# A change to a kernel

A Trainium2 kernel in Tile. Each change is traced through the code before it is run; then its result is given, and at the end why.

## The inputs

From the reference program:

~~~python
D_MODEL = 1024
BATCH = 1
SEQ = 512
DEPTH = 1
DEC_BATCH = 8
DEC_SEQ = 4
PAST_LEN = 4096
PAGE_SIZE = 128
D_CONV = D_MODEL
CONV_K = 31
D_RNN = 5 * D_MODEL // 4
RNN_HEADS = 16
RNN_HEAD_DIM = D_RNN // RNN_HEADS
RNN_CONV_K = 4
RG_C = 8.0
D_FF = 4 * D_MODEL
D_PLE = 256
LN_EPS = 1e-5
DN_ALPHA = (2.0 * DEPTH) ** 0.25
DN_BETA = (8.0 * DEPTH) ** -0.25
OFF_A_VAL = 0
OFF_A_GATE = OFF_A_VAL + D_CONV
OFF_B_X = OFF_A_GATE + D_CONV
OFF_B_GATE = OFF_B_X + D_RNN
OFF_G_A = OFF_B_GATE + D_RNN
OFF_G_B = OFF_G_A + D_MODEL
D_IN = OFF_G_B + D_MODEL
kernel_name = 'conformer_rglru_hybrid_step'
~~~

The reference program's inputs, by name, type and shape:

~~~text
x_prompt: float32 [1, 512, 1024]
x_sample: float32 [8, 4, 1024]
state_conv_a: float32 [1, 8, 30, 1024]
state_conv_b: float32 [1, 8, 3, 1280]
state_h: float32 [1, 8, 1280]
p_prompt: float32 [1, 1, 512, 256]
p_sample: float32 [1, 8, 4, 256]
w_in: float32 [1, 1024, 6656]
w_dw_a: float32 [1, 31, 1024]
b_dw_a: float32 [1, 1024]
ln_a_g: float32 [1, 1024]
ln_a_b: float32 [1, 1024]
w_proj_a: float32 [1, 1024, 1024]
w_dw_b: float32 [1, 4, 1280]
b_dw_b: float32 [1, 1280]
w_rg_a: float32 [1, 16, 80, 80]
b_rg_a: float32 [1, 16, 80]
w_rg_x: float32 [1, 16, 80, 80]
b_rg_x: float32 [1, 16, 80]
rg_lam: float32 [1, 1280]
w_proj_b: float32 [1, 1280, 1024]
w_out: float32 [1, 1024, 1024]
ln1_g: float32 [1, 1024]
ln1_b: float32 [1, 1024]
w_ff1: float32 [1, 1024, 4096]
w_ff2: float32 [1, 4096, 1024]
w_ple_gate: float32 [1, 1024, 1024]
w_ple_proj: float32 [1, 256, 1024]
ln2_g: float32 [1, 1024]
ln2_b: float32 [1, 1024]
~~~

## The kernel

This version passes the check below. Parts that the changes do not touch are left out, as marked.

~~~python
import heapq
from contextlib import ExitStack
import concourse.bass as bass
import concourse.tile as tile
from concourse import mybir
from concourse.masks import make_identity
from concourse._compat import with_exitstack
F32 = mybir.dt.float32
F32R = mybir.dt.float32r
AF = mybir.ActivationFunctionType
OP = mybir.AluOpType
AX = mybir.AxisListType
P = 128
SEQ, NB, NS = 512, 8, 4
T = SEQ + NB * NS
D, DR, DFF, DPLE = 1024, 1280, 4096, 256
HEADS, HD = 16, 80
CK, RK = 31, 4
# ... lines 19 to 40 stand in the diff
    ppool = ctx.enter_context(tc.tile_pool(name="psum", bufs=1, space=bass.MemoryType.PSUM))
    def act(name, dt=F32):
        return apool.tile([P, T], dt, tag="act", name=name)
    def mm_psum(name):
        return ppool.tile([P, 1024], F32, tag="mm", name=name, bufs=3)
    def misc_psum(name):
        return ppool.tile([P, 512], F32, tag="misc", name=name, bufs=2)
    def tok(ps):
        return ps[:, PB:PB + T]
    def tokh(ps, h):
        o, n = HALVES[h]
        return ps[:, PB + o:PB + o + n]
# ... lines 53 to 59 stand in the diff
    eps_t = cpool.tile([P, 1], F32, name="eps_t")
    G.memset(eps_t, EPS)
    ones_f = cpool.tile([P, P], F32, name="ones_f")
    G.memset(ones_f, 1.0 / D)
    S.activation(ones, ones_f, AF.Copy)
    specs = []
    def w_spec(w, row0, nk, col0, ncol):
        src = w[row0:row0 + nk * P, col0:col0 + ncol].rearrange("(k p) m -> p k m", p=P)
        def load(raw):
# ... lines 69 to 72 left out
    KT_BASE = (0, 256, 640, 0, 384)
    def rg_spec(w, g, part):
        kts = (0, 1, 2) if part == 0 else (3, 4)
        used = sum(KT_N[k] for k in kts) * P
        def load(raw):
            G.memset(raw[:, :used], 0.0)
            for hh in range(8):
                lo_r, hi_r = hh * HD, hh * HD + HD
                for kt in kts:
                    a, b = max(lo_r, kt * P), min(hi_r, kt * P + P)
                    if a >= b:
                        continue
                    c0 = KT_BASE[kt] + hh * HD - KT_M0[kt] * P
# ... lines 86 to 146 stand in the diff
            nk = min(4, nkt - k0)
# ... lines 148 to 157 stand in the diff
        nch = nkt // 4
        for h in range(2):
            for j in range(4):
                if h == 0 and j % 2 == 0:
                    for _ in range(nch):
                        chunks.append(next_chunk())
                ps = mm_psum(f"psq{state['next']}_{h}_{j}")
# ... lines 165 to 170 stand in the diff
                if between is not None:
                    between(h, j)
    def split_act(src, name, hi_eng=None, lo_eng=None):
        hi, lo = act(name + "h", F32R), act(name + "l", F32R)
        S.activation(hi, src, AF.Copy)
        (lo_eng or V).tensor_sub(lo, src, hi.bitcast(F32))
        return hi, lo
    w_in = I["w_in"][0]
    for p in range(4):
        plan(w_in, D, 1024 + 256 * p, 1)
        plan(w_in, D, 256 * p, 1)
    plan(w_in, D, 2048, 3)
    plan(w_in, D, 3328, 3)
    def plan_rg(g):
# ... lines 185 to 198 stand in the diff
    plan(I["w_ple_gate"][0], D, 0, 4)
    ff_order = [(1, 0), (1, 1), (2, 0), (1, 2), (2, 1), (1, 3), (2, 2), (2, 3)]
    for kind, q in ff_order:
        if kind == 1:
            plan(I["w_ff1"][0], D, 1024 * q, 4)
# ... lines 204 to 210 left out
    def load_x(half):
        for t in range(5):
            s = act(f"xst{t}_{half}")
            src = xp[P * t:P * t + P] if t < 4 else xs
            nr = P if t < 4 else NB * NS
            nc.sync.dma_start(s[:nr, :512], src[:, 512 * half:512 * half + 512])
            xst[t, half] = s
    def transpose_in(srcs, name):
        ps = mm_psum(name)
        for t, (s, nr) in enumerate(srcs):
            nc.tensor.transpose(ps[:, PB + P * t:PB + P * t + nr], s, ident[:nr, :nr])
        return ps
    x = []
    def transpose_x(half):
        for ct in range(4 * half, 4 * half + 4):
            o = P * (ct % 4)
            ps = transpose_in([(xst[t, half][:(P if t < 4 else 32), o:o + P], P if t < 4 else 32)
# ... lines 228 to 238 stand in the diff
    ctx_a = [apool.tile([P, 2, NB, CK - 1 + NS], F32, tag="act", name=f"ctx_a{j}") for j in range(4)]
    NR_ = RK + 4 + NB + NB * (RK - 1)
    par_r = cpool.tile([P, 10, NR_], F32, name="par_r")
    ctx_b = cpool.tile([P, 10, NB, RK - 1 + NS], F32, name="ctx_b")
    c2 = cpool.tile([P, 10], F32, name="c2")
    nc4 = cpool.tile([P, 10], F32, name="nc4")
    ag = cpool.tile([P, 8], F32, name="ag")
    ab = cpool.tile([P, 8], F32, name="ab")
    hl = cpool.tile([P, 10, 32], F32, name="hl")
    def A(name, ct):
        j = CK + names_a.index(name)
        return par_a[:, ct, j:j + 1]
# ... lines 251 to 281 left out
        ps = misc_psum("ppa")
        for ct in range(8):
# ... lines 284 to 286 left out
        ps = misc_psum("ppr")
        for ct in range(10):
# ... lines 289 to 304 left out
    def param_math():
        lam = par_r[:, :, RK + 3]
        def small(n):
            return cpool.tile([P, 10], F32, name=n)
# ... lines 309 to 311 left out
        S.activation(e, al, AF.Exp, scale=-1.0)
        V.tensor_scalar(d, e, 2.0, None, op0=OP.add)
# ... lines 314 to 317 left out
        for k in (15, 13, 11, 9, 7, 5, 3, 1):
            V.tensor_mul(s, s, z2)
            V.tensor_scalar(s, s, 1.0 / k, None, op0=OP.add)
        V.tensor_mul(s, s, z)
        V.tensor_scalar(nl, nl, 0.0, None, op0=OP.max)
        V.scalar_tensor_tensor(s, s, 2.0, nl, op0=OP.mult, op1=OP.add)
        V.tensor_scalar(c2, s, 4.0, None, op0=OP.mult)
        V.tensor_scalar(nc4, s, -8.0, None, op0=OP.mult)
# ... lines 326 to 337 stand in the diff
            S.activation(cols(self.s2[0], h), cols(self.total, h), AF.Copy)
            V.tensor_sub(cols(self.s2[1], h), cols(self.total, h), cols(self.s2[0], h).bitcast(F32))
        def _mm(self, pair_, h, nm):
            ps = misc_psum(self.n + nm + str(h))
            o, n = HALVES[h]
            for i in range(2):
                nc.tensor.matmul(ps[:, :n], ones, cols(pair_[i], h), start=i == 0, stop=i == 1)
            return ps[:, :n]
        def mean_mm(self, h):
            self.mu[h] = self._mm(self.s2, h, "mu")
        def center(self, h, ct):
            if self.v is None:
                self.v = act(self.n + "v")
            d = cols(self.t[ct], h)
            V.tensor_sub(d, d, self.mu[h])
# ... lines 353 to 361 stand in the diff
        def var_mm(self, h):
            ps = self._mm(self.s2, h, "va")
            S.activation(cols(self.v, h), ps, AF.Sqrt, bias=eps_t)
            V.reciprocal(cols(self.v, h), cols(self.v, h))
        def norm(self, h, ct, eng=None):
            d = cols(self.t[ct], h)
            (eng or V).tensor_mul(d, d, cols(self.v, h))
    sg, u, ca = [None] * 8, [None] * 8, [None] * 8
    sum_a = [None]
    out_a = {}
    def evac_gate_a(mt, ps, h):
        sg[mt] = act(f"sg{mt}")
        S.activation(sg[mt], tok(ps), AF.Sigmoid)
    def evac_val_a(mt, ps, h):
        u[mt] = act(f"u{mt}")
        V.tensor_mul(u[mt], tok(ps), sg[mt])
        sg[mt] = None
        for c in range(2):
# ... lines 380 to 386 stand in the diff
        prod = {}
        def first():
            ca[ct] = act(f"ca{ct}")
            S.activation(ca[ct][:, :SEQ], u[ct][:, :SEQ], AF.Identity, scale=wk(CK - 1), bias=A("b_dw_a", ct))
        def tap(k):
            s = CK - 1 - k
            V.scalar_tensor_tensor(ca[ct][:, s:SEQ], u[ct][:, :SEQ - s], wk(k), ca[ct][:, s:SEQ],
                                   op0=OP.mult, op1=OP.add)
        def products():
            for t in range(NS):
                if t % 2 == 0:
                    prod[t // 2] = apool.tile([P, NB, 2, CK], F32, tag="act", name=f"prod{ct}_{t}")
                G.tensor_mul(prod[t // 2][:, :, t % 2, :], ctx_a[ct // 2][:, ct % 2, :, t:t + CK],
                             par_a[:, ct, 0:CK].unsqueeze(1).to_broadcast([P, NB, CK]))
        def reduce():
            c = ca[ct][:, SEQ:]
            cv = c.rearrange("p (b t) -> p b t", t=NS)
            for t in range(2):
                V.tensor_reduce(cv[:, :, 2 * t:2 * t + 2], prod[t], op=OP.add, axis=AX.X)
            V.tensor_scalar(c, c, A("b_dw_a", ct), None, op0=OP.add)
        def last():
            if ct == 0:
                sum_a[0] = act("sum_a")
# ... lines 410 to 424 stand in the diff
    def state_a():
        for q in range(4):
            nc.sync.dma_start(blocks(O[2][0, 0], q, 8), st_u[32 * q + 2:32 * q + 32, 0])
            for b in range(NB):
                nc.sync.dma_start(blocks(O[5][0, b, CK - 1 - NS:, :], q, 8),
# ... lines 430 to 443 stand in the diff
        bx[mt] = act(f"bx{mt}")
        S.activation(bx[mt], tok(ps), AF.Copy)
        G.tensor_copy(ctx_b[:, mt, :, RK - 1:], bx[mt][:, SEQ:].rearrange("p (b t) -> p b t", t=NS))
# ... lines 447 to 479 stand in the diff
            nc.sync.dma_start(blocks(rows, q, 10), st_b[32 * q + 3:32 * q + 27])
    for p in range(3):
        pair(x, 2 * p, evac_bx)
    def evac_bgate(mt, ps, h):
        gate[mt] = act(f"gate{mt}")
# ... lines 485 to 491 stand in the diff
        def prod(mt, w, isx):
            ps = mm_psum(f"rg{g}_{mt}_{isx}")
            kts = [k for k in range(5) if KT_M0[k] <= mt < KT_M0[k] + KT_N[k]]
            for k in kts:
                c0 = KT_BASE[k] + (mt - KT_M0[k]) * P
                mm(ps, w[0 if k < 3 else 1], c0, cbs[b0 + k], k == kts[0], k == kts[-1])
            ct = b0 + mt
            if not isx:
                th[ct] = act(f"th{ct}")
                S.activation(th[ct], tok(ps), AF.Sigmoid, bias=R("b_rg_a", ct))
            else:
# ... lines 503 to 509 stand in the diff
            S.activation(aa[ct], th[ct], AF.Exp, scale=nc4[:, ct:ct + 1])
            S.activation(th[ct], th[ct], AF.Tanh, scale=c2[:, ct:ct + 1])
        def roots(mt):
# ... lines 513 to 538 stand in the diff
            wx.append(next_chunk())
            for mt in mts:
                prod(mt, wa, 0)
                prod(mt, wx, 1)
# ... lines 543 to 594 stand in the diff
        S.activation(sb[mt], tok(ps), AF.Sigmoid)
    for p in range(4):
# ... lines 597 to 624 stand in the diff
    res = [None] * 8
    sum1 = act("sum1")
    def evac_out(mt, ps, h):
        hs = (0, 1) if h is None else (h,)
        if res[mt] is None:
            res[mt] = act(f"res{mt}")
        for hh in hs if h is not None else (None,):
            r = res[mt] if hh is None else cols(res[mt], hh)
            pp_ = tok(ps) if hh is None else tokh(ps, hh)
            xh = x[mt][0] if hh is None else cols(x[mt][0], hh)
            xl = x[mt][1] if hh is None else cols(x[mt][1], hh)
            st = sum1 if hh is None else cols(sum1, hh)
            V.scalar_tensor_tensor(r, xh.bitcast(F32), ALPHA, pp_, op0=OP.mult, op1=OP.add)
            V.scalar_tensor_tensor(r, xl.bitcast(F32), ALPHA, r, op0=OP.mult, op1=OP.add)
            if mt == 0:
# ... lines 640 to 648 stand in the diff
        s = act(f"pst{t}")
# ... lines 650 to 715 stand in the diff
    res = pp = None
    hid = {}
    def evac_ff1(q):
        hid[q] = [None] * 8
        def f(mt, ps, h):
            t = act(f"ff{q}_{mt}")
            S.activation(t, tok(ps), AF.Relu)
# ... lines 723 to 798 stand in the diff
        "w_ple_gate", "w_ple_proj", "ln2_g", "ln2_b"]
_OUTS = [(1, 512, 1024), (8, 4, 1024), (1, 1, 30, 1024), (1, 1, 3, 1280), (1, 1, 1280),
         (1, 8, 30, 1024), (1, 8, 3, 1280), (1, 8, 1280)]
def kernel(**inputs):
    import numpy as _np
# ... lines 804 to 816 left out
~~~

## The check

Each version is built for the chip and then run in the instruction-level simulator with its race detector on. The run must end, and the outputs must be finite and agree with the reference within bounds. A version can fail by a data race, a semaphore race, a deadlock, NaN or inf, wrong values, a read of memory that it has not written, or a refusal by the build. The simulator fills memory that was never written with NaN and refuses most reads of bytes that still belong to an earlier tile. Tile gives a tile its slot at its first write; tiles of one tag take their slots in the order in which the code first writes them, while other ready work may be reordered; a deadlock over slots is found when the kernel is built.

## Change 1, to the kernel above

~~~diff
--- before.py
+++ after.py
@@ -19,22 +19,36 @@
 EPS = 1e-5
 ALPHA = 2.0 ** 0.25
 PB = 256
-HALVES = ((0, 256), (256, 288))
-MANUAL = ("Activation",)
+HALVES = ((256, 288), (0, 256))
 SLOTS = 68
+RAW_BUFS = 3
+SPLIT_BUFS = 5
 LOAD_AHEAD = 4
-SPLIT_AHEAD = 2
-SPLIT_BUFS = 5
-CONV_RATE = 5.0
-CB_DELAY = 2
-HB_AT = (41, 51)
-LNA_AT = 57
-HP = 0
+HI_AHEAD = 3
+LO_AHEAD = 2
+LEAD = 0.5
+CONV_FIRST = 10.0
+CONV_STEP = 6.4
+LNA = 57
+HB_AT = (40.0, 48.0)
+HB_STEP = (2.0, 1.0)
+class Timed:
+    def __init__(self, eng):
+        self.eng, self.t = eng, 0.0
+    def __getattr__(self, name):
+        fn = getattr(self.eng, name)
+        def call(out, *args, **kw):
+            n = 1
+            for d in (args[0] if name == "tensor_reduce" else out).shape[1:]:
+                n *= d
+            rate = {"reciprocal": 6.4, "tensor_copy": 0.55, "tensor_scalar": 0.6, "memset": 0.3}.get(name, 1.04)
+            self.t += (0.02 if name == "memset" else 0.09) + n * rate / 1000.0
+            return fn(out, *args, **kw)
+        return call
 @with_exitstack
 def tile_hybrid_step(ctx: ExitStack, tc: tile.TileContext, I, O):
     nc = tc.nc
-    if MANUAL:
-        ctx.enter_context(tc.manual_schedule(engines={getattr(mybir.EngineType, e) for e in MANUAL}))
+    ctx.enter_context(tc.manual_schedule())
     cpool = ctx.enter_context(tc.tile_pool(name="const", bufs=1))
     apool = ctx.enter_context(tc.tile_pool(name="act", bufs=SLOTS))
     wpool = ctx.enter_context(tc.tile_pool(name="wts", bufs=1))
@@ -53,7 +67,8 @@
     def cols(t, h):
         o, n = HALVES[h]
         return t[:, o:o + n]
-    V, S, G = nc.vector, nc.scalar, nc.gpsimd
+    V, S, G = Timed(nc.vector), nc.scalar, nc.gpsimd
+    pe = {"t": 0.0}
     ident = cpool.tile([P, P], F32, name="ident")
     make_identity(nc, ident)
     ones = cpool.tile([P, P], F32R, name="ones")
@@ -86,61 +101,81 @@
                     nc.sync.dma_start(raw[a - kt * P:b - kt * P, c0:c0 + HD],
                                       w[g * 8 + hh, a - lo_r:b - lo_r, :])
         specs.append((load, used))
-    raws, splits = {}, {}
-    state = {"next": 0, "loaded": 0, "split": 0, "done": 0}
-    def lo_engine(i):
-        return V
-    def load_raw(j):
-        raws[j] = wpool.tile([P, 1024], F32, tag="raw", name=f"raw{j}", bufs=3)
+    raws, his, splits = {}, {}, {}
+    state = {"next": 0, "loaded": 0, "hi": 0, "lo": 0, "done": 0}
+    def load_raw():
+        j = state["loaded"]
+        raws[j] = wpool.tile([P, 1024], F32, tag="raw", name=f"raw{j}", bufs=RAW_BUFS)
         specs[j][0](raws[j])
         state["loaded"] += 1
-    def split_raw(j):
+    def split_hi():
+        j = state["hi"]
         n = specs[j][1]
-        hi = wpool.tile([P, 1024], F32R, tag="hi", name=f"hi{j}", bufs=SPLIT_BUFS)
+        his[j] = wpool.tile([P, 1024], F32R, tag="hi", name=f"hi{j}", bufs=SPLIT_BUFS)
+        S.activation(his[j][:, :n], raws[j][:, :n], AF.Copy)
+        state["hi"] += 1
+    def split_lo():
+        j = state["lo"]
+        n = specs[j][1]
         lo = wpool.tile([P, 1024], F32R, tag="lo", name=f"lo{j}", bufs=SPLIT_BUFS)
-        S.activation(hi[:, :n], raws[j][:, :n], AF.Copy)
-        lo_engine(j).tensor_sub(lo[:, :n], raws[j][:, :n], hi[:, :n].bitcast(F32))
+        hi, raw = his.pop(j), raws.pop(j)
+        V.tensor_sub(lo[:, :n], raw[:, :n], hi[:, :n].bitcast(F32))
         splits[j] = (hi, lo)
-        del raws[j]
-        state["split"] += 1
+        state["lo"] += 1
     def advance(i):
-        with tc.high_priority(HP):
-            while state["loaded"] < min(len(specs), i + LOAD_AHEAD + 1):
-                load_raw(state["loaded"])
-            while state["split"] < min(len(specs), i + SPLIT_AHEAD + 1, state["done"] + SPLIT_BUFS):
-                split_raw(state["split"])
+        n = len(specs)
+        while state["loaded"] < min(n, i + LOAD_AHEAD + 1):
+            load_raw()
+        while state["hi"] < min(n, i + HI_AHEAD + 1, state["done"] + SPLIT_BUFS):
+            split_hi()
+        while state["lo"] < min(state["hi"], i + LO_AHEAD + 1):
+            split_lo()
     def next_chunk():
         i = state["next"]
         state["next"] += 1
+        need(i)
         advance(i)
         return splits.pop(i)
     def done(n=1):
         state["done"] += n
         advance(state["next"] - 1)
     beside = []
-    def at(chunk, fn):
-        heapq.heappush(beside, (chunk, len(order), fn))
-        order.append(None)
-    order = []
-    def now():
-        return state["next"] - 1
-    def after(delay, fn):
-        at(now() + delay, fn)
-    def run_beside(upto=None):
-        while beside and beside[0][0] <= (now() if upto is None else upto):
-            heapq.heappop(beside)[2]()
+    count = [0]
+    def put(deadline, ready, fn):
+        heapq.heappush(beside, (deadline, count[0], pe["t"] + ready, fn))
+        count[0] += 1
+    def chain(deadline, ready, fns):
+        for f in fns:
+            put(deadline, ready, f)
+    def pop(ok):
+        for i, it in enumerate(sorted(beside)):
+            if ok(it):
+                beside.remove(it)
+                heapq.heapify(beside)
+                it[3]()
+                return True
+        return False
+    def need(chunk):
+        while pop(lambda it: it[0] <= chunk):
+            pass
+    def fill(lead=None):
+        while V.t < pe["t"] + (LEAD if lead is None else lead):
+            if not pop(lambda it: it[2] <= pe["t"]):
+                V.t = pe["t"]
+                return
     def mm(ps, w, c0, a, start, stop, halves=(0, 1)):
         passes = ((w[0], a[0]), (w[0], a[1]), (w[1], a[0]))
         for pi, (ww, aa) in enumerate(passes):
             for h in halves:
                 nc.tensor.matmul(tokh(ps, h), ww[:, c0:c0 + P], cols(aa, h),
                                  start=start and pi == 0, stop=stop and pi == 2)
+                pe["t"] += HALVES[h][1] / 2400.0
     def plan(w, rows, col0, npair):
         for p in range(npair):
             for r in range(0, rows, 4 * P):
                 w_spec(w, r, min(4, (rows - r) // P), col0 + 256 * p, 256)
-    def pair(acts, mt0, evac):
-        nkt = len(acts)
+    def pair(acts, mt0, evac, between=None, nkt=None):
+        nkt = nkt or len(acts)
         pss = [mm_psum(f"ps{state['next']}_{j}") for j in range(2)]
         for k0 in range(0, nkt, 4):
             w = next_chunk()
@@ -148,10 +183,12 @@
             for j in range(2):
                 for k in range(nk):
                     mm(pss[j], w, k * 256 + j * P, acts[k0 + k], k0 + k == 0, k0 + k == nkt - 1)
+                fill()
                 if k0 + nk == nkt:
                     evac(mt0 + j, pss[j], None)
             state["done"] += 1
-            run_beside()
+            if between is not None and k0 == 0:
+                between()
     def quad_halves(acts, mt0, evac, between=None):
         nkt = len(acts)
         chunks = []
@@ -165,6 +202,7 @@
                 for k in range(nkt):
                     mm(ps, chunks[(j // 2) * nch + k // 4], (k % 4) * 256 + (j % 2) * P, acts[k],
                        k == 0, k == nkt - 1, halves=(h,))
+                fill()
                 evac(mt0 + j, ps, h)
                 if h == 1 and j % 2:
                     done(nch)
@@ -185,14 +223,17 @@
         for part in range(2):
             rg_spec(I["w_rg_a"][0], g, part)
             rg_spec(I["w_rg_x"][0], g, part)
+    RG_AT = [len(specs)]
     plan_rg(0)
     plan(w_in, D, 2048 + 768, 2)
     plan(w_in, D, 3328 + 768, 2)
+    RG_AT.append(len(specs))
     plan_rg(1)
     plan(w_in, D, 5632, 4)
     plan(I["w_proj_b"][0], DR, 0, 4)
     plan(w_in, D, 4608, 4)
     plan(I["w_proj_a"][0], D, 0, 4)
+    OUT_AT = len(specs)
     plan(I["w_out"][0], D, 0, 4)
     for j in range(2):
         w_spec(I["w_ple_proj"][0], 0, 2, 512 * j, 512)
@@ -228,11 +269,9 @@
                                for t in range(5)], f"xt{ct}")
             x.append(split_act(tok(ps), f"x{ct}"))
     load_x(0)
-    load_raw(0)
+    load_raw()
     load_x(1)
     transpose_x(0)
-    split_raw(0)
-    transpose_x(1)
     names_a = ("b_dw_a", "ln_a_g", "ln_a_b", "ln1_g", "ln1_b", "ln2_g", "ln2_b")
     NA = CK + len(names_a)
     par_a = cpool.tile([P, 8, NA], F32, name="par_a")
@@ -326,12 +365,12 @@
         V.tensor_scalar(ag, par_a[:, :, CK + 3], ALPHA, None, op0=OP.mult)
         V.tensor_scalar(ab, par_a[:, :, CK + 4], ALPHA, None, op0=OP.mult)
     class Norm:
-        def __init__(self, name, tiles, total, sq_sum_eng=None):
+        def __init__(self, name, tiles, total):
             self.n, self.t, self.total = name, tiles, total
             self.mu, self.rs = {}, {}
             self.v = None
             self.s2 = None
-            self.sq = None
+            self.sq = {}
         def mean_prep(self, h):
             if self.s2 is None:
                 self.s2 = (act(self.n + "sh", F32R), act(self.n + "sl", F32R))
@@ -353,9 +392,12 @@
             if ct == 0:
                 S.activation(cols(self.v, h), d, AF.Square)
             else:
-                sq = act(f"{self.n}sq{ct}_{h}")
-                S.activation(cols(sq, h), d, AF.Square)
-                V.tensor_add(cols(self.v, h), cols(self.v, h), cols(sq, h))
+                if (ct, "sq") not in self.sq:
+                    self.sq[ct, "sq"] = act(f"{self.n}sq{ct}")
+                S.activation(cols(self.sq[ct, "sq"], h), d, AF.Square)
+        def add_sq(self, h, ct):
+            if ct:
+                V.tensor_add(cols(self.v, h), cols(self.v, h), cols(self.sq[ct, "sq"], h))
         def var_prep(self, h):
             S.activation(cols(self.s2[0], h), cols(self.v, h), AF.Copy)
             V.tensor_sub(cols(self.s2[1], h), cols(self.v, h), cols(self.s2[0], h).bitcast(F32))
@@ -380,7 +422,6 @@
             V.transpose(st_u[:, c, mt, :], u[mt][:, SEQ - 32 + 32 * c:SEQ + 32 * c])
         G.tensor_copy(ctx_a[mt // 2][:, mt % 2, :, CK - 1:], u[mt][:, SEQ:].rearrange("p (b t) -> p b t", t=NS))
         queue_conv_a(mt)
-    conv = {"t": 0}
     def queue_conv_a(ct):
         def wk(k):
             return par_a[:, ct, k:k + 1]
@@ -410,15 +451,10 @@
                 V.tensor_copy(sum_a[0], ca[ct])
             else:
                 G.tensor_add(sum_a[0], sum_a[0], ca[ct])
-        t = max(now() + 1, conv["t"])
-        at(t, first)
-        at(t, products)
-        for k in range(CK - 1):
-            at(t, lambda k=k: tap(k))
-            t += 1.0 / CONV_RATE
-        at(t, reduce)
-        at(t, last)
-        conv["t"] = t
+        t = CONV_FIRST + CONV_STEP * ct
+        put(t, 3.0, first)
+        put(t, 3.0, products)
+        chain(t, 6.0, [lambda k=k: tap(k) for k in range(CK - 1)] + [reduce, last])
     st_u = apool.tile([P, 2, 8, 32], F32, tag="act", name="st_u")
     def blocks(w, q, nt):
         return w.rearrange("r (c k i) -> r c k i", k=4, i=32)[:, :, q, :]
@@ -430,14 +466,16 @@
                                   st_u[32 * q + NS * b:32 * q + NS * b + NS, 1])
     load_params()
     for p in range(4):
-        pair(x, 2 * p, evac_gate_a)
+        pair(x, 2 * p, evac_gate_a, between=(lambda: transpose_x(1)) if p == 0 else None, nkt=8)
         if p == 0:
             transpose_params()
             param_math()
             transpose_states()
         pair(x, 2 * p, evac_val_a)
-    state_a()
-    nc.sync.dma_start(O[5][0, :, 0:CK - 1 - NS, :], I["state_conv_a"][0, :, NS:CK - 1, :])
+    def state_ctx():
+        nc.sync.dma_start(O[5][0, :, 0:CK - 1 - NS, :], I["state_conv_a"][0, :, NS:CK - 1, :])
+    put(20, 8.0, state_a)
+    put(30, 40.0, state_ctx)
     bx, cb, cbs, gate, hb = [None] * 10, [None] * 10, [None] * 10, [None] * 10, [None] * 10
     stb = {}
     def evac_bx(mt, ps, h):
@@ -447,33 +485,41 @@
         G.tensor_copy(tb[:, mt, 0:3], bx[mt][:, SEQ - 3:SEQ])
         G.tensor_copy(tb[:, mt, 3:27].rearrange("p (b t) -> p b t", t=3),
                       bx[mt][:, SEQ:].rearrange("p (b t) -> p b t", t=NS)[:, :, 1:])
-        for step in range(3):
-            conv_b(mt, step)
-        after(CB_DELAY, lambda: conv_b(mt, 3))
+        conv_b(mt, 0)
+        dl = RG_AT[mt // 5] - (4 if mt % 5 < 3 else 2) - (2 if mt < 5 else 0)
+        chain(dl, 2.5, [lambda k=k: conv_tap_b(mt, k) for k in range(RK - 1)] + [lambda: conv_b(mt, 2)]
+              + [lambda: put(dl + 2, 1.5, lambda: split_cb(mt))])
+    def split_cb(ct):
+        hi = act(f"cb{ct}h", F32R)
+        S.activation(hi, cb[ct], AF.Copy)
+        def rest():
+            lo = act(f"cb{ct}l", F32R)
+            V.tensor_sub(lo, cb[ct], hi.bitcast(F32))
+            cbs[ct] = (hi, lo)
+        put(RG_AT[ct // 5] - 1, 1.0, rest)
+    def conv_tap_b(ct, k):
+        s = RK - 1 - k
+        V.scalar_tensor_tensor(cb[ct][:, s:SEQ], bx[ct][:, :SEQ - s], par_r[:, ct, k:k + 1], cb[ct][:, s:SEQ],
+                               op0=OP.mult, op1=OP.add)
     def conv_b(ct, step):
         def wk(k):
             return par_r[:, ct, k:k + 1]
         if step == 0:
             cb[ct] = act(f"cb{ct}")
             S.activation(cb[ct][:, :SEQ], bx[ct][:, :SEQ], AF.Identity, scale=wk(RK - 1), bias=R("b_dw_b", ct))
-        elif step == 1:
-            for k in range(RK - 1):
-                s = RK - 1 - k
-                V.scalar_tensor_tensor(cb[ct][:, s:SEQ], bx[ct][:, :SEQ - s], wk(k), cb[ct][:, s:SEQ],
-                                       op0=OP.mult, op1=OP.add)
         elif step == 2:
             c = cb[ct][:, SEQ:].rearrange("p (b t) -> p b t", t=NS)
             V.tensor_scalar(c, ctx_b[:, ct, :, 0:NS], wk(0), R("b_dw_b", ct), op0=OP.mult, op1=OP.add)
             for k in range(1, RK):
                 V.scalar_tensor_tensor(c, ctx_b[:, ct, :, k:k + NS], wk(k), c, op0=OP.mult, op1=OP.add)
-        else:
-            cbs[ct] = split_act(cb[ct], f"cb{ct}")
     tb = apool.tile([P, 10, 32], F32, tag="act", name="tb")
     st_b = apool.tile([P, 10, 32], F32, tag="act", name="st_b")
     G.memset(tb, 0.0)
     G.memset(hl, 0.0)
     def state_b():
         V.transpose(st_b.rearrange("p a b -> p (a b)"), tb.rearrange("p a b -> p (a b)"))
+        put(99, 6.0, store_b)
+    def store_b():
         rows = O[6][0].rearrange("b r d -> (b r) d")
         for q in range(4):
             nc.sync.dma_start(blocks(O[3][0, 0], q, 10), st_b[32 * q:32 * q + 3])
@@ -485,7 +531,6 @@
         S.activation(gate[mt], tok(ps), AF.Gelu_apprx_tanh)
     for p in range(3):
         pair(x, 2 * p, evac_bgate)
-    run_beside(now() + CB_DELAY)
     th, sq, aa, gg = ([None] * 10 for _ in range(4))
     def rg_group(g):
         b0 = 5 * g
@@ -503,7 +548,7 @@
                 gg[ct] = act(f"gg{ct}")
                 S.activation(gg[ct], tok(ps), AF.Sigmoid, bias=R("b_rg_x", ct))
                 G.tensor_mul(gg[ct], gg[ct], cb[ct])
-                cb[ct] = None
+            fill()
         def decay_act(mt):
             ct = b0 + mt
             aa[ct] = act(f"aa{ct}")
@@ -513,26 +558,33 @@
             ct = b0 + mt
             sq[ct] = act(f"sq{ct}")
             S.activation(sq[ct], th[ct], AF.Sqrt)
-        def decay(mt):
-            V.scalar_tensor_tensor(aa[b0 + mt], aa[b0 + mt], 1.0, th[b0 + mt], op0=OP.add, op1=OP.mult)
-        def scan(mt):
+        def finish(ct, dl):
+            hi = act(f"hb{ct}h", F32R)
+            S.activation(hi, gate[ct], AF.Copy)
+            def rest():
+                lo = act(f"hb{ct}l", F32R)
+                V.tensor_sub(lo, gate[ct], hi.bitcast(F32))
+                hb[ct] = (hi, lo)
+            put(dl, 1.0, rest)
+        def scan(mt, dl):
             ct = b0 + mt
-            V.scalar_tensor_tensor(sq[ct], aa[ct], -2.0, sq[ct], op0=OP.add, op1=OP.mult)
-            V.memset(sq[ct][:, 0:1], -1.0)
-            V.scalar_tensor_tensor(gg[ct], gg[ct], -1.0, sq[ct], op0=OP.mult, op1=OP.mult)
-            V.tensor_scalar(aa[ct], aa[ct], -1.0, 1.0, op0=OP.mult, op1=OP.add)
             t8 = cpool.tile([P, NB], F32, tag="t8", name=f"t8_{ct}", bufs=2)
             a0 = aa[ct][:, SEQ::NS]
-            V.tensor_mul(t8, a0, par_r[:, ct, RK + 4:RK + 12])
-            V.tensor_add(gg[ct][:, SEQ::NS], gg[ct][:, SEQ::NS], t8)
-            V.memset(a0, 0.0)
-            V.tensor_tensor_scan(sq[ct], aa[ct], gg[ct], 0.0, op0=OP.mult, op1=OP.add)
-            G.tensor_copy(hl[:, ct, 0:9], sq[ct][:, SEQ - 1::NS])
-            G.tensor_mul(gate[ct], gate[ct], sq[ct])
-            th[ct] = sq[ct] = aa[ct] = gg[ct] = None
-        def finish(mt):
-            ct = b0 + mt
-            hb[ct] = split_act(gate[ct], f"hb{ct}")
+            def last():
+                V.tensor_tensor_scan(sq[ct], aa[ct], gg[ct], 0.0, op0=OP.mult, op1=OP.add)
+                G.tensor_copy(hl[:, ct, 0:9], sq[ct][:, SEQ - 1::NS])
+                G.tensor_mul(gate[ct], gate[ct], sq[ct])
+                put(dl, 3.0, lambda: finish(ct, dl))
+            return [
+                lambda: V.scalar_tensor_tensor(aa[ct], aa[ct], 1.0, th[ct], op0=OP.add, op1=OP.mult),
+                lambda: V.scalar_tensor_tensor(sq[ct], aa[ct], -2.0, sq[ct], op0=OP.add, op1=OP.mult),
+                lambda: V.memset(sq[ct][:, 0:1], -1.0),
+                lambda: V.tensor_scalar(aa[ct], aa[ct], -1.0, 1.0, op0=OP.mult, op1=OP.add),
+                lambda: V.scalar_tensor_tensor(gg[ct], gg[ct], -1.0, sq[ct], op0=OP.mult, op1=OP.mult),
+                lambda: V.tensor_mul(t8, a0, par_r[:, ct, RK + 4:RK + 12]),
+                lambda: V.tensor_add(gg[ct][:, SEQ::NS], gg[ct][:, SEQ::NS], t8),
+                lambda: V.memset(a0, 0.0),
+                last]
         wa, wx = [], []
         for part, mts in ((0, (0, 1)), (1, (2, 3, 4))):
             wa.append(next_chunk())
@@ -543,52 +595,46 @@
                 if mt == 3:
                     done(2)
                 elif mt == 4:
-                    state["done"] += 2
-                run_beside()
+                    done(2)
         for mt in range(5):
             decay_act(mt)
         for mt in range(5):
             roots(mt)
         for mt in range(5):
-            decay(mt)
-            scan(mt)
-            at(HB_AT[g], lambda mt=mt: finish(mt))
+            dl = HB_AT[g] + mt * HB_STEP[g]
+            chain(dl, 11.0 + 0.5 * mt, scan(mt, dl))
     rg_group(0)
     for p in range(3, 5):
         pair(x, 2 * p, evac_bx)
-    state_b()
+    put(36, 6.0, state_b)
     for p in range(3, 5):
         pair(x, 2 * p, evac_bgate)
-    run_beside(now() + CB_DELAY)
     rg_group(1)
     lna = Norm("lna", ca, None)
     cas = [None] * 8
-    def silu(ct):
+    def lna_center():
+        lna.total = None
+        seq = [(h, ct) for ct in range(8) for h in range(2)]
+        for i, (h, ct) in enumerate(seq):
+            put(LNA + 1 + 0.3 * i, 1.5, lambda h=h, ct=ct: lna.center(h, ct))
+            if i:
+                put(LNA + 1.2 + 0.3 * i, 1.5, lambda h=seq[i - 1][0], ct=seq[i - 1][1]: lna.add_sq(h, ct))
+        put(LNA + 6, 1.5, lambda: lna.add_sq(1, 7))
+    def lna_out(ct):
+        V.tensor_mul(ca[ct], ca[ct], lna.v)
         y, s = act(f"lay{ct}"), act(f"las{ct}")
         S.activation(y, ca[ct], AF.Identity, scale=A("ln_a_g", ct), bias=A("ln_a_b", ct))
         S.activation(s, y, AF.Sigmoid)
         G.tensor_mul(y, y, s)
-        cas[ct] = split_act(y, f"cas{ct}")
-    def lna_mean():
-        lna.total = sum_a[0]
-        for h in range(2):
-            lna.mean_prep(h)
-            lna.mean_mm(h)
-    def lna_var():
-        for h in range(2):
-            lna.var_prep(h)
-            lna.var_mm(h)
-    def lna_out(ct):
-        for h in range(2):
-            lna.norm(h, ct)
-        silu(ct)
-    at(LNA_AT, lna_mean)
-    for ct in range(8):
-        for h in range(2):
-            at(LNA_AT + 1 + ct * 0.4, lambda h=h, ct=ct: lna.center(h, ct))
-    at(LNA_AT + 5, lna_var)
-    for ct in range(8):
-        at(LNA_AT + 6 + ct * 0.7, lambda ct=ct: lna_out(ct))
+        def hi_part():
+            hi = act(f"cas{ct}h", F32R)
+            S.activation(hi, y, AF.Copy)
+            def rest():
+                lo = act(f"cas{ct}l", F32R)
+                V.tensor_sub(lo, y, hi.bitcast(F32))
+                cas[ct] = (hi, lo)
+            put(LNA + 14.9, 1.5, rest)
+        put(LNA + 14.5, 3.5, hi_part)
     sb = [None] * 8
     def evac_gb(mt, ps, h):
         sb[mt] = act(f"sb{mt}")
@@ -597,28 +643,55 @@
         pair(x, 2 * p, evac_gb)
     def evac_projb(mt, ps, h):
         V.tensor_mul(sb[mt], tok(ps), sb[mt])
-    for p in range(4):
-        pair(hb, 2 * p, evac_projb)
-        if p == 0:
-            st_h = apool.tile([P, 10, 32], F32, tag="act", name="st_h")
-            V.transpose(st_h.rearrange("p a b -> p (a b)"), hl.rearrange("p a b -> p (a b)"))
+    def state_h():
+        st_h = apool.tile([P, 10, 32], F32, tag="act", name="st_h")
+        V.transpose(st_h.rearrange("p a b -> p (a b)"), hl.rearrange("p a b -> p (a b)"))
+        def store():
             for q in range(4):
                 nc.sync.dma_start(blocks(O[4][0], q, 10), st_h[32 * q:32 * q + 1])
                 nc.sync.dma_start(blocks(O[7][0], q, 10), st_h[32 * q + 1:32 * q + 9])
-    hb = [None] * 10
+        put(99, 5.0, store)
+    put(60, 10.0, state_h)
+    for p in range(4):
+        pair(hb, 2 * p, evac_projb, nkt=10)
+        if p == 1:
+            need(LNA)
+            lna.total = sum_a[0]
+            for h in range(2):
+                lna.mean_prep(h)
+        if p == 2:
+            for h in range(2):
+                lna.mean_mm(h)
+            lna_center()
+    hb = None
     sa = [None] * 8
     def evac_ga(mt, ps, h):
         sa[mt] = act(f"sa{mt}")
         S.activation(sa[mt], tok(ps), AF.Sigmoid)
-    for p in range(4):
+    pair(x, 0, evac_ga)
+    need(LNA + 8)
+    for h in range(2):
+        lna.var_prep(h)
+    pair(x, 2, evac_ga)
+    for h in range(2):
+        lna.var_mm(h)
+    for ct in range(8):
+        put(LNA + 10 + 0.6 * ct, 5.0, lambda ct=ct: lna_out(ct))
+    for p in range(2, 4):
         pair(x, 2 * p, evac_ga)
-    run_beside(now())
     mix = [None] * 8
     def evac_proja(mt, ps, h):
         V.tensor_mul(sa[mt], tok(ps), sa[mt])
         G.tensor_add(sa[mt], sa[mt], sb[mt])
-        mix[mt] = split_act(sa[mt], f"mix{mt}")
-        sa[mt] = sb[mt] = None
+        def hi_part():
+            hi = act(f"mix{mt}h", F32R)
+            S.activation(hi, sa[mt], AF.Copy)
+            def rest():
+                lo = act(f"mix{mt}l", F32R)
+                V.tensor_sub(lo, sa[mt], hi.bitcast(F32))
+                mix[mt] = (hi, lo)
+            put(OUT_AT + mt // 4 - 0.5, 0.6, rest)
+        put(OUT_AT + mt // 4 - 0.7, 1.5, hi_part)
     for p in range(4):
         pair(cas, 2 * p, evac_proja)
     cas = ca = None
@@ -640,9 +713,7 @@
                 G.tensor_copy(st, r)
             else:
                 V.tensor_add(st, st, r)
-    for p in range(2):
-        pair(mix, 2 * p, evac_out)
-    pst = []
+    pst, pin = [], []
     ppr = I["p_prompt"][0, 0]
     psm = I["p_sample"][0].rearrange("b t d -> (b t) d")
     for t in range(5):
@@ -650,66 +721,75 @@
         nr = P if t < 4 else 32
         nc.sync.dma_start(s[:nr, :DPLE], ppr[P * t:P * t + P] if t < 4 else psm)
         pst.append(s)
+    pair(mix, 0, evac_out, nkt=8)
+    pair(mix, 2, evac_out)
+    for ct in range(2):
+        ps = transpose_in([(pst[t][:(P if t < 4 else 32), P * ct:P * ct + P], P if t < 4 else 32)
+                           for t in range(5)], f"pt{ct}")
+        pin.append(split_act(tok(ps), f"p{ct}"))
     ln1 = Norm("ln1", res, sum1)
-    pin = []
+    x1 = [(act(f"x1h{c}", F32R), act(f"x1l{c}", F32R)) for c in range(8)]
+    def center(n, h, cts):
+        for ct in cts:
+            n.center(h, ct)
+            if ct:
+                n.add_sq(h, ct - 1)
+        if cts[-1] == 7:
+            n.add_sq(h, 7)
     def between1(h, j):
         if h == 0 and j == 3:
             ln1.mean_prep(0)
         if h == 1 and j == 0:
             ln1.mean_mm(0)
+            center(ln1, 0, range(0, 3))
         if h == 1 and j == 1:
-            for ct in range(8):
-                ln1.center(0, ct)
+            center(ln1, 0, range(3, 6))
+        if h == 1 and j == 2:
+            center(ln1, 0, range(6, 8))
             ln1.var_prep(0)
     quad_halves(mix, 4, evac_out, between1)
     ln1.var_mm(0)
     ln1.mean_prep(1)
-    for ct in range(2):
-        ps = transpose_in([(pst[t][:(P if t < 4 else 32), P * ct:P * ct + P], P if t < 4 else 32)
-                           for t in range(5)], f"pt{ct}")
-        pin.append(split_act(tok(ps), f"p{ct}"))
-    pst = None
-    ln1.mean_mm(1)
-    x = mix = None
-    x1 = [(act(f"x1h{c}", F32R), act(f"x1l{c}", F32R)) for c in range(8)]
-    acc = [act(f"acc{c}") for c in range(8)]
-    def finish1(h, ct):
-        ln1.norm(h, ct)
-        r = cols(res[ct], h)
-        S.activation(cols(acc[ct], h), r, AF.Identity, scale=ag[:, ct:ct + 1], bias=ab[:, ct:ct + 1])
-        V.tensor_scalar(r, r, A("ln1_g", ct), A("ln1_b", ct), op0=OP.mult, op1=OP.add)
-        S.activation(cols(x1[ct][0], h), r, AF.Copy)
-        V.tensor_sub(cols(x1[ct][1], h), r, cols(x1[ct][0], h).bitcast(F32))
-    for ct in range(8):
-        finish1(0, ct)
+    def finish1(h):
+        def lo(ct):
+            V.tensor_sub(cols(x1[ct][1], h), cols(res[ct], h), cols(x1[ct][0], h).bitcast(F32))
+        for ct in range(8):
+            ln1.norm(h, ct)
+            r = cols(res[ct], h)
+            S.activation(r, r, AF.Identity, scale=A("ln1_g", ct), bias=A("ln1_b", ct))
+            S.activation(cols(x1[ct][0], h), r, AF.Copy)
+            if ct > 1:
+                lo(ct - 2)
+        lo(6)
+        lo(7)
     pp = [None] * 8
-    def evac_pp(mt, ps):
-        pp[mt] = act(f"pp{mt}")
-        S.activation(pp[mt], tok(ps), AF.Copy)
     for j in range(2):
         w = next_chunk()
         for c in range(4):
             ps = mm_psum(f"pps{j}_{c}")
             for k in range(2):
                 mm(ps, w, k * 512 + c * P, pin[k], k == 0, k == 1)
-            evac_pp(4 * j + c, ps)
-        state["done"] += 1
-    pin = None
-    for ct in range(8):
-        ln1.center(1, ct)
-    ln1.var_prep(1)
+            if j == 0 and c == 0:
+                finish1(0)
+                ln1.mean_mm(1)
+            if j == 0 and c == 2:
+                center(ln1, 1, range(8))
+                ln1.var_prep(1)
+            pp[4 * j + c] = act(f"pp{4 * j + c}")
+            S.activation(pp[4 * j + c], tok(ps), AF.Copy)
+        done()
+    acc = [act(f"acc{c}") for c in range(8)]
     def evac_ple(mt, ps, h):
-        hs = (0, 1) if h is None else (h,)
-        t = act(f"pg{mt}_{h}")
         sel = (lambda q: q) if h is None else (lambda q: cols(q, h))
-        S.activation(sel(t), tok(ps) if h is None else tokh(ps, h), AF.Sigmoid)
-        G.tensor_mul(sel(t), sel(t), sel(pp[mt]))
-        G.tensor_add(sel(acc[mt]), sel(acc[mt]), sel(t))
+        a = sel(acc[mt])
+        S.activation(a, tok(ps) if h is None else tokh(ps, h), AF.Sigmoid)
+        V.tensor_mul(a, a, sel(pp[mt]))
+        for part in x1[mt]:
+            V.scalar_tensor_tensor(a, sel(part).bitcast(F32), ALPHA, a, op0=OP.mult, op1=OP.add)
     def between2(h, j):
         if h == 0 and j == 0:
             ln1.var_mm(1)
-            for ct in range(8):
-                finish1(1, ct)
+            finish1(1)
     quad_halves(x1, 0, evac_ple, between2)
     for p in range(2, 4):
         pair(x1, 2 * p, evac_ple)
@@ -723,76 +803,81 @@
             S.activation(t, t, AF.Square)
             hid[q][mt] = split_act(t, f"hid{q}_{mt}")
         return f
-    sum2 = act("sum2")
-    def evac_ff2(last):
-        def f(mt, ps, h):
-            sel = (lambda q: q) if h is None else (lambda q: cols(q, h))
-            V.tensor_add(sel(acc[mt]), sel(acc[mt]), tok(ps) if h is None else tokh(ps, h))
-            if last:
-                if mt == 0:
-                    G.tensor_copy(sum2, acc[0])
-                else:
-                    V.tensor_add(sel(sum2), sel(sum2), sel(acc[mt]))
-        return f
-    ln2 = Norm("ln2", acc, sum2)
+    def evac_ff2(mt, ps, h):
+        a = acc[mt] if h is None else cols(acc[mt], h)
+        V.tensor_add(a, a, tok(ps) if h is None else tokh(ps, h))
+    yp = O[0][0]
+    ys = O[1].rearrange("b t d -> (b t) d")
+    rows = {}
+    stats = {}
+    def turn(ps, t, cts, c0):
+        nr = P if t < 4 else 32
+        for ct in cts:
+            nc.tensor.transpose(ps[:nr, c0 + P * (ct % 4):c0 + P * (ct % 4) + P],
+                                acc[ct][:, P * t:P * t + nr], ident)
+        return ps[:nr, c0:c0 + 512]
+    def row_stats(t, j, ps):
+        nr = P if t < 4 else 32
+        if t not in stats:
+            stats[t] = (cpool.tile([P, 2, 6], F32, tag="bn", name=f"bn{t}", bufs=3),
+                        cpool.tile([P, 2], F32, tag="mv", name=f"mv{t}", bufs=3))
+        V.bn_stats(stats[t][0][:nr, j, :], ps)
+    def row_scale(t):
+        nr = P if t < 4 else 32
+        bn, mv = stats[t]
+        V.bn_aggr(mv[:nr], bn[:nr])
+        S.activation(mv[:nr, 1:2], mv[:nr, 1:2], AF.Sqrt, bias=eps_t[:nr])
+        V.reciprocal(mv[:nr, 1:2], mv[:nr, 1:2])
+    def row_out(t, j, ps):
+        nr = P if t < 4 else 32
+        mv = stats[t][1]
+        c = slice(512 * j, 512 * j + 512)
+        y = act(f"y{t}_{j}")[:nr, :512]
+        V.scalar_tensor_tensor(y, ps, mv[:nr, 0:1], rows["g"][:nr, c], op0=OP.subtract, op1=OP.mult)
+        V.scalar_tensor_tensor(y, y, mv[:nr, 1:2], rows["b"][:nr, c], op0=OP.mult, op1=OP.add)
+        nc.sync.dma_start((yp[P * t:P * t + P] if t < 4 else ys)[:, c], y)
+    def tile_out(t):
+        ps = mm_psum(f"yo{t}")
+        parts = [turn(ps, t, range(4 * j, 4 * j + 4), 512 * j) for j in range(2)]
+        for j in range(2):
+            row_stats(t, j, parts[j])
+        row_scale(t)
+        for j in range(2):
+            row_out(t, j, parts[j])
+    early = {}
     def between3(h, j):
-        if h == 0 and j == 3:
-            ln2.mean_prep(0)
-        if h == 1 and j == 0:
-            ln2.mean_mm(0)
-        if h == 1 and j == 1:
-            for ct in range(8):
-                ln2.center(0, ct)
-            ln2.var_prep(0)
-        if h == 1 and j == 3:
-            ln2.mean_prep(1)
+        if h == 0 and j == 0:
+            for nm in ("g", "b"):
+                rows[nm] = wpool.tile([P, D], F32, tag="raw", name=f"rows_{nm}", bufs=RAW_BUFS)
+                nc.sync.dma_start(rows[nm], I["ln2_" + nm].to_broadcast([P, D]))
+        if h == 0 and j == 2:
+            for t in (0, 1):
+                early[t] = turn(misc_psum(f"ye{t}"), t, range(4), 0)
+        if h == 1 and j < 3:
+            tile_out((4, 2, 3)[j])
     for kind, q in ff_order:
         if kind == 1:
             e = evac_ff1(q)
             for p in range(4):
                 pair(x1, 2 * p, e)
         elif q < 3:
-            e = evac_ff2(False)
             for p in range(4):
-                pair(hid[q], 2 * p, e)
+                pair(hid[q], 2 * p, evac_ff2)
             hid[q] = None
         else:
-            e = evac_ff2(True)
             for p in range(2):
-                pair(hid[q], 2 * p, e)
-            quad_halves(hid[q], 4, e, between3)
-    def finish2(h):
-        for ct in range(8):
-            ln2.norm(h, ct)
-            r = cols(acc[ct], h)
-            S.activation(r, r, AF.Identity, scale=A("ln2_g", ct), bias=A("ln2_b", ct))
-    yp = O[0][0]
-    ys = O[1].rearrange("b t d -> (b t) d")
-    def store(t):
-        nr = P if t < 4 else 32
-        ps = mm_psum(f"yo{t}")
-        for ct in range(8):
-            nc.tensor.transpose(ps[:nr, P * ct:P * ct + P], acc[ct][:, P * t:P * t + nr], ident)
-        for j in range(2):
-            s = act(f"yst{t}_{j}")
-            if j == 0:
-                S.activation(s[:nr, :512], ps[:nr, :512], AF.Copy)
-            else:
-                V.tensor_copy(s[:nr, :512], ps[:nr, 512:])
-            dst = yp[P * t:P * t + P] if t < 4 else ys
-            nc.sync.dma_start(dst[:, 512 * j:512 * j + 512], s[:nr, :512])
-    ln2.var_mm(0)
-    ln2.mean_mm(1)
-    finish2(0)
-    for ct in range(8):
-        ln2.center(1, ct)
-    ln2.var_prep(1)
-    ln2.var_mm(1)
-    store(0)
-    store(1)
-    finish2(1)
-    for t in (2, 3, 4):
-        store(t)
+                pair(hid[q], 2 * p, evac_ff2)
+            quad_halves(hid[q], 4, evac_ff2, between3)
+    for t in (0, 1):
+        row_stats(t, 0, early[t])
+    ps = mm_psum("yo01")
+    late = [turn(ps, t, range(4, 8), 512 * t) for t in (0, 1)]
+    for t in (0, 1):
+        row_stats(t, 1, late[t])
+        row_scale(t)
+    for t in (0, 1):
+        row_out(t, 0, early[t])
+        row_out(t, 1, late[t])
 _INS = ["x_prompt", "x_sample", "state_conv_a", "state_conv_b", "state_h", "p_prompt", "p_sample",
         "w_in", "w_dw_a", "b_dw_a", "ln_a_g", "ln_a_b", "w_proj_a", "w_dw_b", "b_dw_b", "w_rg_a", "b_rg_a",
         "w_rg_x", "b_rg_x", "rg_lam", "w_proj_b", "w_out", "ln1_g", "ln1_b", "w_ff1", "w_ff2",
~~~

### Trace

1. Diff in order.
- Constants: `HALVES` swapped, `LEAD`, `CONV_*`, `HB_*`; `Timed` counts VectorE time; `tc.manual_schedule()` now covers every engine.
- `advance`: hi and lo splits apart; tags `raw` 3, `hi`/`lo` 5.
- `beside`: a deadline heap with `need` and `fill`.
- `pair`: `between`, `nkt`; `transpose_x(1)` moves into the first pair.
- `Norm`: one square tile per ct, plus `add_sq`.
- Conv B taps, RG scan and mix splits become queued tasks on tag `act`, 68 slots; conv A and LNA were queued already.
- `evac_ple` writes `acc` directly; the output layer norm becomes `bn_stats` on transposed PSUM rows, with `rows` in tag `raw` and tags `bn`, `mv`.

2. Halves and banks. `tok` begins at column 256. Half 0 is PSUM columns 512..799, half 1 is 256..511: one bank each, 288 and 256 columns. Tags `mm` (3 x 2 banks) and `misc` (2) make 8 banks. No matmul crosses a bank.

3. Can the weight ring stall? In `advance(i)` a regular pair has loaded i+5, hi i+4, lo i+3; loading raw i+4 leaves raws i+2..i+4 live: three, the tag's size. In the RG group at i=31, done=28: hi and lo reach 33, loaded 36, raws 33..35: three again. In `quad_halves` at i=87, done=84: hi = min(91, 89) = 89, above 87. The ring closes.

4. Are queued operands set before use? Chunk numbers: conv A 0..15, bx 16..21, gate 22..27, rg0 28..31, bx 32..35, gate 36..39, rg1 40..43, gb 44..51, proj_b 52..63, ga 64..71, proj_a 72..79, out from 80. `cbs` 0..4 have deadline 27, and 5..9 have 39, with `split_cb(8)` and `split_cb(9)` at 40; `need(40)` runs before the rg1 matmuls. `hb` ends at 52 (48 + 4), met by `need(52)`. `sum_a` ends at 54.8, met by `need(LNA)`. The deadline-99 stores are met by chunk 99, since the feed-forward runs well past it. Nothing is read as None.

5. New tail. `bn_stats` reads 512 PSUM columns; `row_out` has one PSUM tensor and one SBUF tensor, within the Trainium skill's PSUM rule of at most one tensor input from PSUM. `rows` takes two `raw` tiles when all chunks are loaded and split. Tokens 256..543 are final after h=0, so `tile_out` for 4, 2, 3 reads finished `acc`. New const space is under 300 bytes.

6. Does tag `act` stay within 68? Delaying the scans lengthens lives: `th`, `aa`, `sq`, `gg` of each group-0 column wait for `scan(mt, dl)`, dl = 40, 42, 44, 46, 48, where they used to be emitted right after `roots`. What is ready before them decides, so the `Timed` clock is run by hand.

7. PE clock: a regular chunk is 24 x 544/2400 = 5.44 us. rg0 has 2+3+3+3+2 = 13 column products x 3 passes x 0.227 = 8.8 us. Chunk 40 begins at 28 x 5.44 + 8.8 + 8 x 5.44 = 204.7 us. Conv A taps carry ready 6.0 after the first value evacuation at about 19.0, so VectorE idles up to about 24.5. About 181 us is therefore available up to chunk 40.

8. VectorE work in that span, by `Timed` rates: 35 weight lo splits, about 40 us; six value evacuations and their transposes, 5.4; conv A per column 18.2 for taps + 1.2 for reduces + 0.1 = 19.5, five columns with deadlines 10, 16.4, 22.8, 29.2, 35.6: 98 us; ten conv B at 3.0: 30; `state_b` 0.4. Sum about 174, leaving 7 us. The column-0 scan (40) and its lo split take about 4. Next is deadline 42, held by both conv A column 5 (10 + 6.4 x 5 = 42.0) and scan 1 (40 + 2 = 42.0); the tie goes to the lower `count[0]`, which is conv A, queued in chunks 8..11. It needs 19.5 us against some 3 left. So scans 1..4 are not emitted by `need(40)`, which forces only deadlines up to 40. An estimate wrong by ten microseconds does not alter this.

9. Live `act` tiles after `need(40)`, before rg1's first `th`:
- x hi and lo, read later by `evac_ga` and `evac_out`: 16.
- `ca` 0..4: 5; `u` 5..7: 3; `sum_a`: 1; `ctx_a[3]`: 1.
- `ca5` with two `prod` tiles if column 5 has begun: 3, otherwise `ctx_a[2]`: 1.
- `st_b`, whose store waits behind deadline 99: 1.
- `cb` 5..9, still needed by `G.tensor_mul(gg[ct], gg[ct], cb[ct])`: 5; `cbs` 5..9: 10.
- `gate` 1..9: 9; `hb[0]`: 2.
- `th`, `aa`, `sq`, `gg` of columns 1..4: 16.
The sum is 72, or 70 if conv A column 5 has not begun. Either is over 68, and rg1 then adds `th5` and `gg5`.

10. Can anything free a slot first? A release needs the tile's last accessor. `cbs` are freed by rg1 matmuls, `cb` by later GpSimd multiplies, `th`, `aa` and `gg` of group 0 by later scans on VectorE, `sq` by the GpSimd multiplies behind them, `u` by later taps, `prod` by later reduces, `ca` by `lna_out`. All stand behind the first writes that lack slots, such as `V.tensor_sub(lo, cb[ct], hi.bitcast(F32))`. With `tc.manual_schedule()` on every engine, no later scan can be moved ahead. VectorE or ScalarE waits for a slot whose release sits behind that wait: a cycle.

11. Other lives, briefly: `ln1` holds seven square tiles across both halves, when conv and gate tiles are gone. That place is secondary.

12. Forecast: operands, banks and the weight ring hold. The fault met first is slot exhaustion in tag `act` around chunk 40, found as a deadlock when the kernel is built. The remaining doubt is the hand count, 70 to 72 against 68.

Verdict before the run: it deadlocks (chance of passing: 22 in 100).

### Result

The version deadlocked.

~~~text
DeadlockException: Deadlock detected!
Tile hb0h_3029 (needed by I-3030, InstActivation from kernel.py::563) is waiting for a slot of tag 'act' of pool 'act' (bufs=68); all of that tag's slots are held by aa1_2543, aa2_2546, aa3_2549, aa4_2552, ca0_616, ca1_947, ca2_1283, ca3_1936, ca4_2261, ca5_2669, cb5_1866, cb5h_2787, cb5l_2828, cb6_2684, cb6h_2789, cb6l_2830, cb7_2722, cb7h_2826, cb7l_2870, cb8_2837, cb8h_2956, cb8l_2996, cb9_2877, cb9h_2998, cb9l_3027, ctx_a3_146, gate0_1979, gate1_2009, gate2_2121, gate3_2152, gate4_2270, gate5_2300, gate6_3001, gg1_2391, gg2_2445, gg3_2494, gg4_2535, prod5_0_2671, prod5_2_2674, sq1_2557, sq [cut]
Tile raw44_3176 (needed by I-3177, InstDMACopy from kernel.py::84) is waiting for a slot of tag 'raw' of pool 'wts' (bufs=3); all of that tag's slots are held by raw41_2959, raw42_3039, raw43_3106.
Tile rg1_0_0_3188 (needed by I-3189, InstMatmult from kernel.py::170) is waiting for a slot of tag 'mm' of pool 'psum' (bufs=3); all of that tag's slots are held by ps36_1_2880, ps38_0_3037, ps38_1_3038.
If the tiles on a line above must be live at the same time, raise bufs= for their tag or give some of them another tag.
  line 898, in kernel: with tile.TileContext(nc) as tc:
~~~

## Trying a fix

Steps 6, 9 and 10 found it, slightly late: ScalarE stops at `hb0h`, before `gate7`, with sixteen `th`/`aa`/`sq`/`gg` tiles of columns 1 to 4 filling tag `act` (list cut). Scan deadlines in `HB_AT` and `HB_STEP` must fall before further tiles pile up, in both groups.

~~~diff
--- before.py
+++ after.py
@@ -31,6 +31,6 @@
 CONV_STEP = 6.4
 LNA = 57
-HB_AT = (40.0, 48.0)
-HB_STEP = (2.0, 1.0)
+HB_AT = (34.0, 46.0)
+HB_STEP = (1.0, 1.0)
 class Timed:
     def __init__(self, eng):
~~~

Group 0 now scans by chunks 34 to 38, each column turning five tiles into two. Counted by hand with conv A half done, some 60 tiles are live before rg1, 65 after its roots, 67 once `sb0` and `sb1` exist; `need(46)` then frees more. Old deadline 48 could have reached 69. The queue and operands stay intact. The remaining risks are a miscount near 67 and a later fault in the new tail. Chance of passing: 74 in 100.

The patched version passed the check.

The build of the patched version confirms that earlier scan deadlines remove the deadlock; its outputs were checked in the simulator, not on a chip. It confirms neither the hand counts of 60, 65 and 67 nor the 69 feared for deadline 48. Group 1's earlier start was not run alone, so its need is unproven. The patch cures the fault for the check: scans and hb splits release tiles sooner. It gives up group 0's two-chunk spacing and the scans' later deadlines, while the queue stays.

## Why change 1 failed

The rule comes from the statement of the check: a tile takes its slot at its first write, and tiles of one tag are first written in code order. When every engine keeps its order, a release that depends on the waiting write, or on work behind it on its engine, cannot come first. Before the change, `decay(mt)` and `scan(mt)` were emitted straight after `roots(mt)`, so the `th`, `aa`, `sq` and `gg` tiles of group 0 had their last uses in the code before the later gate and rg1 tiles were first written. After it, the message shows `aa1` to `aa4` and `gg1` to `gg4` still held when `hb0h` finds no slot.

On a chip. The build stops while the instructions are being ordered, so no program exists and nothing reaches a chip.

The trace in hindsight. The forecast of a slot deadlock was right; steps 6 and 10 decided it, with step 8's conclusion that scans 1 to 4 were still unfinished.

Step 7, "= 13 column products x 3 passes x 0.227 = 8.8 us": `prod` runs for both gates, so there are 26 products, about 17.7 us, and chunk 40 begins near 213.5, not 204.7. Step 8's remainder becomes about 15 us, by which column 5 still does not fit. Its timing is off too: the number of `ca5_2669` is lower than that of `cb6_2684`, so column 5 had begun before `cb6`, well before chunk 40.

Step 10, "first writes that lack slots, such as" the cb lo: `cb9l_3027` had its slot; the write that lacked one was that of `hb0h`. Step 9's state of 70 to 72 tiles was not reached: the build stopped at 68, during the gate chunks before rg1.

To carry over. When inline work becomes deadline-queued tasks on in-order engines, count the tag's live tiles at each first write, queued or inline, including ties in deadline and tiles kept by postponed consumers; where no slot is free, see that some release can come without that write.
